# A change to a kernel

A Trainium2 kernel in Tile. Each change is traced through the code before it is run; then its result is given, and at the end why.

## The inputs

From the reference program:

~~~python
D_MODEL = 1024
BATCH = 1
SEQ = 1024
DEPTH = 2
N_META = 16
N_A_LAYERS = DEPTH // 2
N_B_LAYERS = DEPTH - N_A_LAYERS
POOL_WINDOWS = (2, 4, 8, 16)
N_POOL_GROUPS = len(POOL_WINDOWS)
POOL_GROUP_DIM = D_MODEL // N_POOL_GROUPS
HEAD_DIM = 64
N_Q_HEADS = D_MODEL // HEAD_DIM
N_KV_HEADS = max(1, N_Q_HEADS // 8)
GROUP = N_Q_HEADS // N_KV_HEADS
ATTN_DIM = N_Q_HEADS * HEAD_DIM
KV_DIM = N_KV_HEADS * HEAD_DIM
WINDOW = 128
BLOCK = 128
N_BUCKETS = 32
MAX_DISTANCE = 128
D_FF = (((8 * D_MODEL + 2) // 3 + 255) // 256) * 256
EPS = 1e-6
PAD_FRONT = (-N_META) % BLOCK
DEPTH_2 = 1
D_MIX = D_MODEL
D_A = D_MIX // 2
D_B = D_MIX - D_A
HEAD_A = 64
G_A = D_A // HEAD_A
HEAD_B = 64
H_B = D_B // HEAD_B
CHUNK = 128
DECAY_RANK = 64
ICLR_RANK = 64
LN_EPS = 1e-5
GN_EPS = 64e-5
ALPHA = (2 * DEPTH_2) ** 0.25
BETA = (8 * DEPTH_2) ** -0.25
N_COLS_A = 3 * D_A
N_COLS_B = 4 * D_B + DECAY_RANK + ICLR_RANK
N_COLS = N_COLS_A + N_COLS_B
_drawn_inputs = setup_inputs
def setup_inputs(seed=0):
    out = dict(first_inputs(seed))
    for name, value in second_inputs(seed + 1).items():
        if name != "x":
            out[name + "_2"] = value
    return out
def setup_inputs(seed=0):
    import zlib
    import numpy as np
    out = dict(_drawn_inputs(seed))
    spreads = {}
    factors = {'b_k': 24.984,
     'b_q': 3.522,
     'sinks': 8.0,
     'ln_v_g_2': 6.254,
     'ln_v_b_2': 28.554,
     'w_up_2': 4.854,
     'k_k_2': 25.876,
     'gn_g_2': 8.0,
     'gn_b_2': 42.921,
     'ln_b_2': 2.858,
     'b_spatial_2': 3.606}
    for name, (base, spread) in spreads.items():
        noise = np.random.default_rng([zlib.crc32(name.encode()), seed]).standard_normal(out[name].shape)
        drawn = base * np.exp(spread * noise) if base else spread * noise
        out[name] = __import__('jax').numpy.asarray(drawn.astype(out[name].dtype))
    for name, factor in factors.items():
        out[name] = (out[name] * factor).astype(out[name].dtype)
    return out
~~~

## The kernel

This version passes the check below. Parts that the changes do not touch are left out, as marked.

~~~python
import math
from contextlib import ExitStack
import numpy as np
import concourse.bass as bass
import concourse.tile as tile
from concourse import mybir
F32 = mybir.dt.float32
F32R = mybir.dt.float32r
AF = mybir.ActivationFunctionType
ALU = mybir.AluOpType
AX = mybir.AxisListType
PSUM = bass.MemoryType.PSUM
DRAM = bass.MemoryType.DRAM
D = 1024
KT = 8
T = 1024
NM = 16
TM = T + NM
DFF = 2816
NF = DFF // 128
EPS = 1e-6
NEG = -1e30
WINDOWS = (2, 4, 8, 16)
H0 = (((0, 264, 88), (264, 264, 88)), ((528, 512, 128),))
H1 = (((16, 512, 128),), ((528, 512, 128),))
HT = 528
NT = 67
WSETS = 4
ALPHA = 2.0 ** 0.25
LN_EPS = 1e-5
GN_EPS = 64e-5
CDEC = -0.5 * math.exp(-0.5)
# ... lines 33 to 45 left out
VEC, NVEC = _vec_layout()
def _col(v):
    return np.ascontiguousarray(v.reshape(-1, 128).T)
def host_arrays(x, meta_tokens, norm_mix_pre, norm_mix_post, norm_ffn_pre, norm_ffn_post, pool_w,
# ... lines 50 to 57 left out
    a["hs_tok"] = np.concatenate([np.zeros((16, D), np.float32), hs], axis=0)
    wgu = f(w_gate_up).reshape(2, KT, 128, 2, NF, 128)
    a["wgu"] = np.ascontiguousarray(wgu.transpose(0, 4, 3, 2, 1, 5)).reshape(2, 2 * NF, 128, 1024)
    a["wdn"] = np.ascontiguousarray(f(w_down).reshape(2, NF, 128, 1024))
    pw = f(pool_w)[0].reshape(4, 2, 128, 256)
    a["pw"] = np.ascontiguousarray(pw.transpose(2, 0, 1, 3)).reshape(128, 2048)
    cols = {}
    for nm, arr in (("mpre", norm_mix_pre), ("mpost", norm_mix_post), ("fpre", norm_ffn_pre), ("fpost", norm_ffn_post)):
# ... lines 66 to 78 left out
    for nm, arr in (("mu", mu_b_2), ("b_ada", b_ada_2), ("c", c_2), ("w0", w0_2), ("a0", a0_2), ("k_k", k_k_2),
                    ("k_a", k_a_2), ("r_k", r_k_2), ("gn_g", gn_g_2), ("gn_b", gn_b_2), ("lnv_g", ln_v_g_2),
                    ("lnv_b", ln_v_b_2), ("ln_g", ln_g_2), ("ln_b", ln_b_2)):
# ... lines 82 to 93 left out
    for nm, (o, w) in VEC.items():
# ... lines 95 to 97 left out
def const_arrays():
    c = {}
    band = np.zeros((2, 128, 4, 112), np.float32)
    for z in range(2):
        for i, w in enumerate(WINDOWS):
            for t in range(112):
                n = min(t + 1, w) if z == 0 else w
# ... lines 105 to 129 left out
WAIT = {
# ... lines 131 to 135 left out
VECTOR = {
# ... lines 137 to 142 left out
PRIO = 50
PRIO2 = 50
PRIO3 = 60
class Weights:
    def __init__(self, h, l):
        self.h, self.l = h, l
    def at(self, col):
        n = 1024 // len(self.h)
        i, c = col // n, col % n
        return self.h[i][:, c:c + 128], self.l[i][:, c:c + 128]
class K:
    def __init__(self, tc, A, out):
        self.tc, self.nc, self.A, self.out = tc, tc.nc, A, out
        self.t = 0.0
        self.events = set()
        self.res = dict(ring=1)
        self.threads = []
        self.nw = 0
        self.freed = []
        self.last = None
    def spawn(self, gen, prio=1):
        self.threads.append([gen, 0.0 + self.t, prio, None])
    def ready(self, th):
        w = th[3]
# ... lines 167 to 199 left out
    def can(self, th):
        w = th[3]
        return w[1] in self.events if w[0] == "ev" else self.res[w[1]] >= w[2]
    def eng(self, name, i, k):
        return self.nc.vector if VECTOR[name[:2]][i] >> k & 1 else self.nc.gpsimd
    def soon(self, n):
        return self.tc.high_priority(offset=n)
    def mm(self, out, lhsT, rhs, start=True, stop=True):
        n = 1
        for d in out.shape[1:]:
            n *= d
        m = out.shape[0]
        if lhsT.dtype == F32R:
            self.t += max(n / 2.25, 104.0 if m > 64 else 64.0) + 4
        elif m > 64:
            self.t += max(n / 0.6, 213.0)
        else:
            self.t += max(n / 0.87, 93.0 if m > 32 else 50.0)
        self.last = self.nc.tensor.matmul(out, lhsT, rhs, start=start, stop=stop).ins
    def tp(self, out, src, n=128):
        self.t += 107.0
        self.last = self.nc.tensor.transpose(out, src, self.eye[:n, :n]).ins
    def after(self, ins, what=None):
        self.tc.add_manual_dep(ins.ins, (what or self.last).name, mybir.DependencyInfo(mybir.DependencyClass.NoSync, mybir.DependencyReason.SCHED_ONLY), reason="after")
    def load(self, out, src):
        self.after(self.nc.sync.dma_start(out=out, in_=src))
    def mm3(self, ps, units, w, first=True, last=True):
        n = len(units)
        for i, (wt, col, u, v) in enumerate(units):
            a, b = wt.at(col)
            self.mm(ps[:, :w], a, u, first and i == 0, False)
            self.mm(ps[:, :w], a, v, False, False)
            self.mm(ps[:, :w], b, u, False, last and i == n - 1)
        yield 0
    def ht(self, name, dt=F32, shape=(HT,)):
        return self.ap.tile([128, *shape], dt, tag="t", name=name, bufs=NT)
    def tt(self, name, dt=F32):
        return self.ht(name, dt)[:, :512]
    def tiny(self, tag, name, w=8):
        return self.cp.tile([128, w], F32, tag=tag, name=name, bufs=3)
    def pg(self, name):
        return self.ps.tile([128, 512], F32, tag="g", name=name)
    def pss(self, name):
        return self.p2.tile([128, 512], F32, tag="s", name=name)
    def v(self, name, k):
        o, _ = VEC[name]
        return self.vecs[:, o + k:o + k + 1]
    def split_weight(self, src, name, gain=None, halves=False):
        nc = self.nc
        raw = self.wp.tile([128, 1024], F32, tag="wr", name=f"wr_{name}", bufs=2)
        if halves:
            h = [self.ht(f"wh{i}_{name}", F32R, (512,)) for i in range(2)]
            l = [self.ht(f"wl{i}_{name}", F32R, (512,)) for i in range(2)]
            dep = self.last
        else:
            h = [self.wp.tile([128, 1024], F32R, tag="wh", name=f"wh_{name}", bufs=WSETS)]
            l = [self.wp.tile([128, 1024], F32R, tag="wl", name=f"wl_{name}", bufs=WSETS)]
            self.nw += 1
            dep = self.freed[self.nw - WSETS - 1] if self.nw > WSETS else None
        ld = nc.sync.dma_start(out=raw if len(src.shape) == 2 else raw.rearrange("p (f c) -> p f c", f=src.shape[1]), in_=src)
        if dep is not None:
            self.after(ld, dep)
        n = 1024 // len(h)
        for i in range(len(h)):
            r = raw[:, n * i:n * i + n]
            if gain is None:
                nc.scalar.activation(out=h[i], in_=r, func=AF.Copy)
                nc.vector.tensor_tensor(out=l[i], in0=r, in1=h[i].bitcast(F32), op=ALU.subtract)
                continue
            for k in range(KT):
                c, g = slice(128 * k, 128 * k + 128), self.v(gain, k)
                nc.scalar.activation(out=h[i][:, c], in_=r[:, c], func=AF.Copy, scale=g)
                nc.vector.scalar_tensor_tensor(out=l[i][:, c], in0=r[:, c], scalar=g, in1=h[i][:, c].bitcast(F32), op0=ALU.mult, op1=ALU.subtract)
        return Weights(h, l)
    def done(self, n=1):
        self.freed += [self.last] * n
    def xunits(self, w, X, c0, n):
        s = slice(c0 - X["base"], c0 - X["base"] + n)
        return [(w, 128 * k, X["h"][k][:, s], X["l"][k][:, s]) for k in range(KT)]
    def stats_sum(self, sq, chunk, name, eps=EPS):
        _, w, ts = chunk
        ps = self.pss(f"st_{name}")
        for j in range(w // ts):
            self.mm(ps[:ts, j:j + 1], sq[:, j * ts:(j + 1) * ts], self.ones[:, 0:1])
        return self.stats_pow(ps, chunk, name, eps)
    def stats_pow(self, ps, chunk, name, eps):
        nc = self.nc
        _, w, ts = chunk
        nt = w // ts
        with self.soon(PRIO3 if "a0" in name else PRIO2):
            v = self.tiny("stv", f"stv_{name}", 4)
            nc.vector.tensor_scalar(out=v[:ts, :nt], in0=ps[:ts, :nt], scalar1=1.0 / D, scalar2=eps, op0=ALU.mult, op1=ALU.add)
            r = self.tiny("str", f"str_{name}", 4)
            nc.gpsimd.tensor_tensor(out=r[:ts, :nt], in0=v[:ts, :nt], in1=self.nhalf[:ts, :nt], op=ALU.pow)
            dg = self.tt(f"dg_{name}")
            nc.vector.tensor_copy(dg[:ts, :128 * nt].rearrange("p (a b) -> p a b", b=128), r[:ts, :nt].unsqueeze(2).to_broadcast([ts, nt, 128]))
        return dg
    def stats_spread(self, dg, chunk, name):
        _, w, ts = chunk
        pb = self.pss(f"sb_{name}")
        for j in range(w // ts):
            self.tp(pb[:, j * ts:(j + 1) * ts], dg[:ts, 128 * j:128 * j + 128], ts)
        rb = self.ht(f"rb_{name}")
        with self.soon(PRIO3 if "a0" in name else PRIO2):
            self.nc.scalar.activation(out=rb[:, :w], in_=pb[:, :w], func=AF.Copy)
        return rb
    def sq_add(self, acc, src, w, first, eng=None, pool=False):
        nc = self.nc
        if first:
            nc.scalar.activation(out=acc[:, :w], in_=src, func=AF.Square)
            return
        sq = self.tt("sq")
        if pool:
            nc.gpsimd.tensor_tensor(out=sq[:, :w], in0=src, in1=src, op=ALU.mult)
        else:
            nc.scalar.activation(out=sq[:, :w], in_=src, func=AF.Square)
        (eng or nc.gpsimd).tensor_tensor(out=acc[:, :w], in0=acc[:, :w], in1=sq[:, :w], op=ALU.add)
    def finish(self, y, sq, ch, ci, g_post, g_pre, src, dst, X):
        nc = self.nc
        c0, w, _ = ch
        nm = f"{X['name']}_{ci}"
        w_sum, w_spread, w_col, w_x, w_nsum, w_nspread = WAIT[X["name"][:2]]
        if "h" not in X:
            X["h"], X["l"] = [None] * KT, [None] * KT
            X["base"] = c0
        s = slice(c0 - X["base"], c0 - X["base"] + w)
        old = {}
        def fetch(k):
            if k < KT:
                old[k] = self.ht(f"old_{nm}_{k}")[:, :w]
                self.after(nc.sync.dma_start(out=old[k], in_=src[k][:, c0:c0 + w]))
        for k in range(3):
            fetch(k)
        yield w_sum
        dg = self.stats_sum(sq, ch, f"p{nm}")
        yield w_spread
        rb = self.stats_spread(dg, ch, f"p{nm}")
        mod = g_pre == "mod"
        late = not mod and "s" not in X
        sqn = None if mod else self.ht(f"sqn_{nm}")
        for k in range(KT):
            fetch(k + 3)
            hn = y[k][:, s]
            if not late and X["h"][k] is None:
                X["h"][k], X["l"][k] = self.ht(f"xh_{nm}_{k}", F32R), self.ht(f"xl_{nm}_{k}", F32R)
            nc.vector.scalar_tensor_tensor(out=hn, in0=hn, scalar=self.v(g_post, k), in1=rb[:, :w], op0=ALU.mult, op1=ALU.mult)
            self.eng(X["name"], 1, k).tensor_tensor(out=hn, in0=hn, in1=old.pop(k), op=ALU.add)
            nc.sync.dma_start(out=dst[k][:, c0:c0 + w], in_=hn)
            if not mod:
                self.sq_add(sqn, hn, w, k == 0, self.eng(X["name"], 2, k))
            if not late:
                xh, xl = X["h"][k][:, s], X["l"][k][:, s]
                if mod:
                    t = self.tt(f"md_{nm}_{k}")[:, :w]
                    nc.scalar.activation(out=t, in_=hn, func=AF.Identity, scale=self.mod[:, 8 + k:9 + k], bias=self.mod[:, k:k + 1])
                    nc.scalar.activation(out=xh, in_=t, func=AF.Copy)
                    nc.vector.tensor_tensor(out=xl, in0=t, in1=xh.bitcast(F32), op=ALU.subtract)
                else:
                    g = self.v(g_pre, k)
                    nc.scalar.activation(out=xh, in_=hn, func=AF.Copy, scale=g)
                    nc.vector.scalar_tensor_tensor(out=xl, in0=hn, scalar=g, in1=xh.bitcast(F32), op0=ALU.mult, op1=ALU.subtract)
            yield w_col * w
        yield w_x
        if not late:
            self.events.add(f"x{nm}")
        if mod:
            self.events.add(f"s{nm}")
            return
        yield w_nsum
        dg = self.stats_sum(sqn, ch, f"n{nm}")
        yield w_nspread
        sb = self.stats_spread(dg, ch, f"n{nm}")
        if not late:
            X["s"][ci] = sb
            self.events.add(f"s{nm}")
            return
# ... lines 376 to 390 left out
    def mixer0(self, Xs):
        nc, A = self.nc, self.A
        win = [self.ht(f"win{z}")[:, :448] for z in range(2)]
        xs, pwt, wins = [], [], []
        def fetch(j):
            n = 48 if j == 9 else 128
            t = [self.tt(f"xt{j}_{i}") for i in range(2)]
            for i in range(2):
                nc.sync.dma_start(out=t[i][:n], in_=A["hs_tok"][112 * j:112 * j + n, 512 * i:512 * i + 512])
            xs.append(t)
            if j < 2:
                nc.sync.dma_start(out=win[j], in_=A["c_win"][j])
        def scales(j):
            n = 48 if j == 9 else 128
            ss = self.tiny("ss", f"ss{j}", 2)
            for i in range(2):
# ... lines 407 to 411 left out
                else:
                    nc.scalar.activation(out=junk[:n, :512], in_=x, func=AF.Square, accum_out=ss[:n, i:i + 1])
            v = self.tiny("sv", f"sv{j}", 1)
            nc.vector.tensor_scalar(out=v[:n], in0=ss[:n, 0:1], scalar1=ss[:n, 1:2], scalar2=D * EPS, op0=ALU.add, op1=ALU.add)
# ... lines 416 to 418 left out
            nc.vector.tensor_scalar(out=wj[:n, :448], in0=win[j > 0][:n], scalar1=r[:n], scalar2=math.sqrt(D), op0=ALU.mult, op1=ALU.mult)
            wins.append(wj)
        def blocks(a, b):
            for j in range(a, b):
                if j + 2 < 10:
                    fetch(j + 2)
                scales(j)
                if j in (1, 2):
                    pwt.append(self.split_weight(A["pw"][:, 1024 * j - 1024:1024 * j], f"pw{j - 1}"))
                if j == 1:
                    nc.sync.dma_start(out=self.eye, in_=A["c_eye"])
# ... lines 430 to 433 left out
        def band(ch, nm, gi):
            c0, w, _ = ch
            r = []
            for kk in range(2):
                k = 2 * gi + kk
                ph, pl = self.ht(f"ph{nm}_{k}", F32R)[:, :w], self.ht(f"pl{nm}_{k}", F32R)[:, :w]
                ps = self.pss(f"pool{nm}_{k}")
                t = c0
                while t < c0 + w:
                    j, o = t // 112, t % 112
                    n = min(112 - o, c0 + w - t)
                    s = 48 if j == 9 else 128
                    self.mm(ps[:, t - c0:t - c0 + n], xs[j][k // 4][:s, 128 * (k % 4):128 * (k % 4) + 128], wins[j][:s, 112 * gi + o:112 * gi + o + n])
                    t += n
                g = self.v("g_mpre0", k)
                with self.soon(PRIO):
                    nc.scalar.activation(out=ph, in_=ps[:, :w], func=AF.Copy, scale=g)
                    nc.vector.scalar_tensor_tensor(out=pl, in0=ps[:, :w], scalar=g, in1=ph.bitcast(F32), op0=ALU.mult, op1=ALU.subtract)
                r.append((ph, pl))
            return r
        def product(y, ch, nm, s, gi, sp, sq):
            w = ch[1]
            for m in range(2):
                units = []
                for kk in range(2):
                    wi = 2 * gi + kk
                    units.append((pwt[wi // 4], 256 * (wi % 4) + 128 * m, *sp[kk]))
                po = self.pg(f"po{nm}_{gi}_{m}")
                yield from self.mm3(po, units, w)
                mt = 2 * gi + m
                if len(y) == mt:
                    y.append(self.ht(f"y0{nm[0]}_{mt}"))
                o = y[mt][:, s]
                nc.scalar.activation(out=o, in_=po[:, :w], func=AF.Copy, scale=self.v("pool_scale", mt))
                self.sq_add(sq, o, w, mt == 0, self.eng("a0", 0, mt), pool=mt % 4 == 3)
        def second_half():
            yield ("ev", "xa0A_1")
            yield 10000
            for j in range(5, 10):
                blocks(j, j + 1)
                yield 6000
            yield 9000
            ch, y, sq = H0[1][0], [], self.ht("sqy0_10")
            for i in range(2):
                sp = []
                for k in range(2):
                    sp.append(band(ch, "10", 2 * i + k))
                    yield 9000
                yield ("acq", "ring", 1)
                pwt[i] = self.split_weight(A["pw"][:, 1024 * i:1024 * i + 1024], f"pw{i}B")
                for k in range(2):
                    yield from product(y, ch, "10", slice(0, ch[1]), 2 * i + k, sp[k], sq)
                self.done()
                self.res["ring"] += 1
            self.spawn(self.finish(y, sq, ch, 0, "g_mpost0", "g_fpre0", A["xT"], self.hsd[0], Xs[1]))
        y = []
        for ci, ch in enumerate(H0[0]):
            nm = f"0{ci}"
            s = slice(ch[0] - H0[0][0][0], ch[0] - H0[0][0][0] + ch[1])
            sq = self.ht(f"sqy0_{nm}")
            sp = band(ch, nm, 0)
            for gi in range(4):
                nx = band(ch, nm, gi + 1) if gi < 3 else None
                yield from product(y, ch, nm, s, gi, sp, sq)
                sp = nx
            self.spawn(self.finish(y, sq, ch, ci, "g_mpost0", "g_fpre0", A["xT"], self.hsd[0], Xs[0]))
        self.done(2)
        self.spawn(second_half())
    def ffn(self, layer, X, chunks, tail, size=4):
        nc, A = self.nc, self.A
        nm = X["name"]
        base = chunks[0][0]
        acc = [None] * KT
        hid = {}
        def up(f):
            yield ("acq", "ring", 1)
            ws = {}
            def product(i, ci):
                c0, w, _ = chunks[ci]
                if ci == 0:
                    ws[i] = self.split_weight(A["wgu"][layer, 2 * f + i], f"{'gu'[i]}{nm}_{f}")
                p = self.pg(f"p{'gu'[i]}{nm}_{f}_{ci}")
                yield from self.mm3(p, self.xunits(ws[i], X, c0, w), w)
                if ci == len(chunks) - 1:
                    self.done()
                return p
            for ci, (c0, w, _) in enumerate(chunks):
                if f == 0:
                    yield ("ev", f"x{nm}_{ci}")
                pg = yield from product(0, ci)
                pu = yield from product(1, ci)
                if f == 0 and "s" in X:
                    yield ("ev", f"s{nm}_{ci}")
                g, u = self.tt("fg")[:, :w], self.tt("fu")[:, :w]
                o = slice(c0 - base, c0 - base + w)
                if "s" in X:
                    sb = X["s"][ci][:, :w]
                    with self.soon(PRIO):
                        nc.vector.tensor_tensor(out=g, in0=pg[:, :w], in1=sb, op=ALU.mult)
                        nc.scalar.activation(out=g, in_=g, func=AF.Silu)
                        nc.vector.tensor_tensor(out=u, in0=pu[:, :w], in1=sb, op=ALU.mult)
                    nc.vector.tensor_tensor(out=g, in0=g, in1=u, op=ALU.mult)
                else:
                    with self.soon(PRIO):
                        nc.scalar.activation(out=u, in_=pg[:, :w], func=AF.Tanh, scale=0.5)
                        nc.vector.scalar_tensor_tensor(out=g, in0=u, scalar=1.0, in1=pg[:, :w], op0=ALU.add, op1=ALU.mult)
                        nc.vector.scalar_tensor_tensor(out=g, in0=pu[:, :w], scalar=0.5, in1=g, op0=ALU.mult, op1=ALU.mult)
                if ci == 0:
                    hh, hl = hid[f] = [self.ht(f"h{n}{nm}_{f}", F32R) for n in "hl"]
                nc.scalar.activation(out=hh[:, o], in_=g, func=AF.Copy)
                nc.vector.tensor_tensor(out=hl[:, o], in0=g, in1=hh[:, o].bitcast(F32), op=ALU.subtract)
            self.res["ring"] += 1
        def add(m, ch, p, first):
            if acc[m] is None:
                acc[m] = self.ht(f"acc{nm}_{m}")
            o = acc[m][:, ch[0] - base:ch[0] - base + ch[1]]
            with self.soon(PRIO):
                if first:
                    nc.scalar.activation(out=o, in_=p[:, :ch[1]], func=AF.Copy)
                else:
                    nc.vector.tensor_tensor(out=o, in0=p[:, :ch[1]], in1=o, op=ALU.add)
            return o
        def down(fs, end=False):
            n = 8 // len(fs)
            sq = {}
            for mp in range(0, KT, n):
                yield ("acq", "ring", 1)
                src = A["wdn"][layer, fs[0]:fs[-1] + 1, :, 128 * mp:128 * (mp + n)].rearrange("f p c -> p f c")
                w = self.split_weight(src, f"d{nm}_{fs[0]}_{mp}")
                for m in range(mp, mp + n):
                    for ci, ch in enumerate(chunks):
                        c = slice(ch[0] - base, ch[0] - base + ch[1])
                        p = self.pg(f"pd{nm}_{fs[0]}_{m}_{ci}")
                        yield from self.mm3(p, [(w, 128 * (n * i + m - mp), hid[f][0][:, c], hid[f][1][:, c]) for i, f in enumerate(fs)], ch[1])
                        o = add(m, ch, p, fs[0] == 0)
                        if end:
                            if m == 0:
                                sq[ci] = self.ht(f"sqf{nm}_{ci}")
                            with self.soon(PRIO):
                                self.sq_add(sq[ci], o, ch[1], m == 0, self.eng(tail[-1]["name"], 0, m))
                self.done()
                self.res["ring"] += 1
            if end:
                for ci, ch in enumerate(chunks):
                    self.spawn(self.finish(acc, sq[ci], ch, ci, *tail))
        f = 0
        groups = []
        while f < NF:
            groups.append(list(range(f, min(f + size, NF))))
            f += size
        for f in groups[0]:
            yield from up(f)
        for g0, g1 in zip(groups, groups[1:]):
            yield from up(g1[0])
            yield from down(g0)
            for f in g1[1:]:
                yield from up(f)
        yield from down(groups[-1], True)
    def attention(self, h, X, Xn):
        nc, A, xp = self.nc, self.A, self.xp
        kh, kl, vt = self.kh, self.kl, self.vt
        q0, nq, _ = H1[h][0]
        nm = X["name"]
        if h == 0:
            yield ("ev", "at0")
        for ci in range(len(H0[h])):
            yield ("ev", f"s{nm}_{ci}")
        b8, pad, sink, rd = self.b8, self.pad, self.sink, self.rd
        vT = self.ht(f"vT{h}")
        if h == 0:
            vT0 = xp.tile([128, 128], F32, tag="vT0", name="vT0")
            for t in (kh, kl):
# ... lines 606 to 613 left out
        def kv_out(which, p, ch):
            c0, w, _ = ch
            o = slice(kb + c0, kb + c0 + w)
            if which == 0:
                t = self.tt("kvt")[:, :w]
                nc.vector.tensor_scalar(out=t, in0=p[:, :w], scalar1=0.125, scalar2=b8, op0=ALU.mult, op1=ALU.add)
                nc.scalar.activation(out=kh[:, o], in_=t, func=AF.Copy)
                nc.vector.tensor_tensor(out=kl[:, o], in0=t, in1=kh[:, o].bitcast(F32), op=ALU.subtract)
            else:
                nc.scalar.activation(out=vT[:, c0 - X["base"]:c0 - X["base"] + w], in_=p[:, :w], func=AF.Identity, bias=self.v("b_v", 0))
        for which, n2 in enumerate("kv"):
            yield ("acq", "ring", 1)
            w2 = self.split_weight(A["wkv"][which], f"{n2}{h}", "g_kv")
            for ch in H0[h]:
                p = self.pg(f"p{n2}_{ch[0]}")
                yield from self.mm3(p, self.xunits(w2, X, ch[0], ch[1]), ch[1])
                kv_out(which, p, ch)
            self.done()
# ... lines 632 to 634 left out
        for i in range(8):
            yield ("acq", "ring", 1)
            w2 = self.split_weight(A["wq"][i], f"q{i}{h}", "g_mpre1")
            p = self.pg(f"pq{i}{h}")
            yield from self.mm3(p, self.xunits(w2, X, q0, nq), nq)
            self.done()
            self.res["ring"] += 1
# ... lines 642 to 645 left out
        p = self.pss(f"pvt{h}")
        for j, src in enumerate(blocks[:4]):
            self.tp(p[:, 128 * j:128 * j + 128], src)
        j0 = 0 if h == 0 else 1
        nc.scalar.activation(out=vt[:, j0:j0 + 4], in_=p.rearrange("p (a b) -> p a b", b=128), func=AF.Copy)
# ... lines 651 to 654 left out
        def q_tiles(i):
            bias = xp.tile([128, 2, 256], F32, tag="bias", name=f"bias{i}{h}", bufs=2)
            src = bass.AP(tensor=rd.tensor, offset=127 + i * 128 * 384, ap=[[383, 128], [8 * 128 * 384, 2], [1, 256]])
            self.load(bias, src)
            qh, ql = self.ht(f"qh{i}{h}", F32R)[:, :nq], self.ht(f"ql{i}{h}", F32R)[:, :nq]
            t = qf[i][:, :nq]
            nc.scalar.activation(out=qh, in_=t, func=AF.Copy)
            nc.vector.tensor_tensor(out=ql, in0=t, in1=qh.bitcast(F32), op=ALU.subtract)
            qs[i] = (qh, ql, bias)
            qf[i] = None
        def cut(i):
            oh[i], ol[i] = self.ht(f"oh{i}{h}", F32R)[:, :nq], self.ht(f"ol{i}{h}", F32R)[:, :nq]
            o = o_t[i][:, :nq]
            nc.scalar.activation(out=oh[i], in_=o, func=AF.Copy)
            nc.vector.tensor_tensor(out=ol[i], in0=o, in1=oh[i].bitcast(F32), op=ALU.subtract)
        def attend(j):
            for n in range(j, 16, NTH):
# ... lines 672 to 677 left out
                l = xp.tile([128, 2, 2, 256], F32, tag="l", name=f"l{nm}", bufs=3)
                m = self.tiny("am", f"am{nm}", 4)
                pq = [self.pss(f"qk{nm}_{e}") for e in range(2)]
                for bb in range(2):
# ... lines 682 to 684 left out
                    masked = h == 0 and b == 0
                    for x, (u, v) in enumerate(((qh, kh), (qh, kl), (ql, kh))):
                        for e in range(2):
                            pa = slice(64 * e, 64 * e + 64)
                            self.mm(pq[e][:, 256 * bb:256 * bb + 256], u[pa, qsl], v[pa, ks], x == 0, x == 2 and not masked)
                    if masked:
                        for e in range(2):
                            self.mm(pq[e][:, :256], self.ones[64 * e:64 * e + 1, :], pad[64 * e:64 * e + 1, :], False, True)
                for bb in range(2):
                    for e in range(2):
# ... lines 695 to 747 left out
        NTH = 3
# ... lines 749 to 760 left out
        O = dict(h=oh, l=ol, base=q0)
        y = []
        sq = self.ht(f"sqo{h}")
        for m in range(8):
            yield ("acq", "ring", 1)
            w2 = self.split_weight(A["wo"][m], f"wo{m}{h}")
            p = self.pg(f"po{m}{h}")
            yield from self.mm3(p, self.xunits(w2, O, q0, nq), nq)
            self.done()
            self.res["ring"] += 1
            y.append(self.ht(f"yo{m}{h}"))
            o = y[m][:, :nq]
            nc.scalar.activation(out=o, in_=p[:, :nq], func=AF.Identity, bias=self.v("b_o", m))
# ... lines 774 to 776 left out
    def biases(self):
        nc, A, xp = self.nc, self.A, self.xp
        self.b8 = self.cp.tile([128, 1], F32, name="b8")
        nc.vector.tensor_scalar(out=self.b8, in0=self.v("b_k", 0), scalar1=0.125, scalar2=None, op0=ALU.mult)
        hot = xp.tile([128, 512], F32, tag="bias", name="hot", bufs=2)[:32, :384]
        self.after(nc.scalar.dma_start(out=hot, in_=A["c_hot"]))
        relb = self.cp.tile([32, 16], F32, name="relb")
        self.after(nc.scalar.dma_start(out=relb, in_=A["rel_bias"]))
        band = xp.tile([128, 512], F32, tag="bias", name="band", bufs=2)[:16, :384]
        self.after(nc.scalar.dma_start(out=band, in_=A["c_band"]))
        self.pad = xp.tile([65, 256], F32, tag="pad", name="pad")
        for e in range(2):
            self.after(nc.scalar.dma_start(out=self.pad[64 * e:64 * e + 1], in_=A["c_pad"]))
        self.sink = self.cp.tile([128, 16], F32, name="sink")
        self.after(nc.scalar.dma_start(out=self.sink, in_=A["sinks"].to_broadcast([128, 16])))
# ... lines 792 to 795 left out
        self.rd = self.dp.tile([16, 128, 384], F32, name="reld")
        nc.scalar.dma_start(out=self.rd, in_=band.unsqueeze(1).to_broadcast([16, 128, 384]))
    def modulation(self):
        nc, A = self.nc, self.A
        yield 60000
        yield from self.biases()
        self.mod = self.cp.tile([128, 24], F32, name="mod")
        sc = self.cp.tile([128, 8], F32, name="silu_c")
        o, _ = VEC["c"]
        nc.scalar.activation(out=sc, in_=self.vecs[:, o:o + 8], func=AF.Silu)
        md = self.dp.tile([6, 512], F32, name="modd")
        for i in range(3):
            acc = self.xp.tile([128, 1024], F32, tag="l", name=f"moda{i}", bufs=3)
            for k in range(8):
                raw = self.xp.tile([128, 1024], F32, tag="l", name=f"ada{k}_{i}", bufs=3)
                self.after(nc.scalar.dma_start(out=raw, in_=A["w_ada"][k, i]))
                if k == 0:
                    nc.vector.tensor_scalar(out=acc, in0=raw, scalar1=sc[:, k:k + 1], scalar2=None, op0=ALU.mult)
                else:
                    nc.vector.scalar_tensor_tensor(out=acc, in0=raw, scalar=sc[:, k:k + 1], in1=acc, op0=ALU.mult, op1=ALU.add)
                yield 9000
            for j in range(2):
                ps = self.pss(f"mod{i}{j}")
                self.mm(ps[0:1, :], self.ones[:, 0:1], acc[:, 512 * j:512 * j + 512])
                row = self.tt(f"modr{i}{j}")
                nc.scalar.activation(out=row[0:1, :], in_=ps[0:1, :], func=AF.Copy)
                nc.scalar.dma_start(out=md[2 * i + j:2 * i + j + 1, :], in_=row[0:1, :])
        nc.scalar.dma_start(out=self.mod, in_=md.rearrange("a (b p) -> p (a b)", p=128))
        o, n = VEC["b_ada"]
        nc.vector.tensor_tensor(out=self.mod, in0=self.mod, in1=self.vecs[:, o:o + n], op=ALU.add)
        nc.vector.tensor_scalar(out=self.mod[:, 8:16], in0=self.mod[:, 8:16], scalar1=1.0, scalar2=None, op0=ALU.add)
        self.events.add("at0")
    def consts2(self):
        nc, A, rp = self.nc, self.A, self.rp
        def ld(name, key, shape):
            t = rp.tile(shape, F32, name=name, bufs=1)
            nc.sync.dma_start(out=t, in_=A[key])
            return t
# ... lines 834 to 836 left out
        d = rp.tile([128, 29], F32, name="derived", bufs=1)
        o, _ = VEC["mu"]
        nc.vector.tensor_scalar(out=d[:, 0:17], in0=self.vecs[:, o:o + 17], scalar1=-1.0, scalar2=1.0, op0=ALU.mult, op1=ALU.add)
        o, _ = VEC["k_a"]
        nc.vector.tensor_scalar(out=d[:, 17:21], in0=self.vecs[:, o:o + 4], scalar1=-1.0, scalar2=1.0, op0=ALU.mult, op1=ALU.add)
        o, _ = VEC["w0"]
# ... lines 843 to 847 left out
        self.shp = rp.tile([128, 17], F32, name="shp", bufs=1)
    def gemm2(self, src, h, X, name):
        c0, n, _ = H1[h][0]
        yield ("acq", "ring", 1)
        w = self.split_weight(src, name)
        p = self.pg(f"p{name}")
        yield from self.mm3(p, self.xunits(w, X, c0, n), n)
        self.done()
        self.res["ring"] += 1
        return p
# ... lines 858 to 876 left out
    def gmlp_gemm(self, which, m, h, X):
        nc, rp = self.nc, self.rp
        n2 = f"g{'uvg'[which]}{m}{h}"
        p = yield from self.gemm2(self.A["win"][4 * which + m], h, X, n2)
        t = self.tt(f"s{n2}")
        if which < 2:
            nc.scalar.activation(out=t, in_=p, func=AF.Gelu_apprx_tanh)
        else:
            nc.scalar.activation(out=t, in_=p, func=AF.Tanh, scale=0.5)
            nc.vector.scalar_tensor_tensor(out=t, in0=t, scalar=1.0, in1=p, op0=ALU.add, op1=ALU.mult)
        nc.sync.dma_start(out=self.gd[h][which, m], in_=t)
        self.events.add(n2)
    def gmlp(self, h, ms=range(4)):
        nc = self.nc
        for m in ms:
            nm = f"{m}_{h}"
            yield ("ev", f"gv{m}{h}")
            yield ("ev", f"gu{m}{h}")
            yield ("ev", f"gg{m}{h}")
            yield ("acq", "TG"[h], 6)
# ... lines 897 to 902 left out
            for e in range(2):
                self.mm(pc[64 * e:64 * e + 64, :128], self.ones[:, :64], wsp[:, e])
            C = wc[:, 256:384]
            for e in range(2):
# ... lines 907 to 921 left out
            sq = self.tt(f"gq{nm}")
            nc.scalar.activation(out=sq, in_=xc, func=AF.Square)
            sm2 = self.tiny("gs2", f"gs2{nm}")
            nc.vector.reduce_sum(out=sm2, in_=sq.rearrange("p (a d) -> p a d", d=64), axis=AX.X)
# ... lines 926 to 946 left out
    def rwkv(self, p, h):
        nc, rp = self.nc, self.rp
        nm = f"{p}_{h}"
# ... lines 950 to 962 left out
        wup = rp.tile([128, 128], F32, tag="wup", name=f"wup{nm}", bufs=2)
        self.load(wup, self.A["wup"][:, pr])
        sq = tl("kq")
        nc.scalar.activation(out=sq, in_=k, func=AF.Square, scale=self.v("k_k", p))
        yield 7500
        pz, pa = self.pss(f"zw{nm}"), self.pss(f"za{nm}")
# ... lines 969 to 974 left out
        for c in range(8):
            Lc = L[:, 64 * c:64 * c + 64]
            nc.vector.tensor_tensor_scan(out=Lc, data0=self.ones[:, :64], data1=Lc, initial=0.0, op0=ALU.mult, op1=ALU.add)
        nc.scalar.activation(out=E, in_=L, func=AF.Exp)
        nc.scalar.activation(out=L, in_=L, func=AF.Exp, scale=-1.0)
        nc.vector.tensor_scalar(out=a, in0=a, scalar1=0.5, scalar2=0.5, op0=ALU.mult, op1=ALU.add)
        ps = self.pss(f"kt{nm}")
# ... lines 982 to 995 left out
        if own:
            AR = [tl(f"AR{g}_", 2, 4, 64) for g in range(2)]
        else:
            yield ("acq", "AR", 1)
            AR = [rp.tile([128, 2, 4, 64], F32, tag="AR", name=f"AR{g}_{nm}", bufs=6) for g in range(2)]
        BK = [tl(f"BK{par}_", 4, 2, 64) for par in range(2)]
# ... lines 1002 to 1007 left out
        pcol = rp.tile([128, 8], F32, tag="pcol", name=f"pcol{nm}", bufs=3)
# ... lines 1009 to 1021 left out
        W = [[tl(f"W{e}{g}_", 4, 128) for g in range(2)] for e in range(2)]
# ... lines 1023 to 1025 left out
        for g in range(2):
            pq = [self.pss(f"A{nm}_{g}{e}") for e in range(2)]
            for e in range(2):
                for j in range(4):
                    c = 4 * g + j
                    pe = slice(64 * e, 64 * e + 64)
                    self.mm(pq[e][:, 128 * j:128 * j + 128], BK[c % 2][pe, c // 2].rearrange("p s t -> p (s t)"), AR[g][pe, :, j])
            for e, ps in enumerate(pq):
                p4 = ps.rearrange("p (c r x) -> p r c x", r=2, x=128)
                for par in range(2):
# ... lines 1036 to 1042 left out
        nd = self.dp.tile([64, 256], F32, name=f"nd{nm}")
# ... lines 1044 to 1048 left out
        sm3 = lambda n2: rp.tile([64, 16, 16], F32, tag=n2, name=f"{n2}{nm}", bufs=1)
# ... lines 1050 to 1057 left out
        for src, dst, n2 in ((Xm, Un, "ud"), (pd, Tn, "td")):
            ud = self.dp.tile([64, 256], F32, name=f"{n2}{nm}")
            nc.sync.dma_start(out=ud, in_=src.rearrange("p a b -> p (a b)"))
            dv = dst.rearrange("p (q t) -> p q t", t=64)
            for par in range(2):
# ... lines 1063 to 1073 left out
        HV = [tl(f"HV{par}_", 4, 2, 64) for par in range(2)]
        ps = self.pss(f"vt{nm}")
# ... lines 1076 to 1089 left out
        F = [tl(f"F{g}_", 2, 2, 128) for g in range(2)]
        pf = []
        for g in range(2):
            ps = self.pss(f"F{nm}_{g}")
            p4 = ps.rearrange("p (c e x) -> p c e x", e=2, x=128)
            for j in range(2):
                self.tp(p4[:, j, :, 0:64], AR[g][:, 0, 2 * j:2 * j + 2].rearrange("p c t -> p (c t)"))
            pf.append((ps, p4))
        yield 2000
        for g in range(2):
# ... lines 1100 to 1114 left out
        def units(fn):
            for e in range(2):
                for cp in range(4):
                    for par in range(2):
                        fn(e, cp, par, slice(64 * par, 64 * par + 64))
        v4 = lambda ps: ps.rearrange("p (e c t) -> p e c t", e=2, t=64)
        U, Tm = v4(Un), v4(Tn)
        ps = self.pss(f"P1{nm}")
# ... lines 1123 to 1134 left out
        ps = self.pss(f"P2{nm}")
# ... lines 1136 to 1143 left out
        ps = self.pss(f"U6{nm}")
# ... lines 1145 to 1151 left out
        G = Tn.rearrange("p (c e t) -> p c e t", e=2, t=64)
# ... lines 1153 to 1167 left out
        QM = [tl(f"QM{par}_", 4, 128) for par in range(2)]
# ... lines 1169 to 1181 left out
        S = rp.tile([128, 9, 64], F32, tag="S", name=f"S{nm}", bufs=2)
# ... lines 1183 to 1197 left out
        if h == 0:
            s0 = rp.tile([128, 64], F32, name=f"S0_{p}", bufs=1)
# ... lines 1200 to 1202 left out
        py = [self.pss(f"y{nm}_{e}") for e in range(2)]
# ... lines 1204 to 1222 left out
        yq = self.tt(f"yq{nm}")
        nc.scalar.activation(out=yq, in_=yt, func=AF.Square)
        v8 = self.tiny("v8", f"v8{nm}")
        nc.vector.reduce_sum(out=v8, in_=yq.rearrange("p (a d) -> p a d", d=64), axis=AX.X)
# ... lines 1227 to 1232 left out
        ps = self.pss(f"yo{nm}")
# ... lines 1234 to 1239 left out
        self.after(nc.sync.dma_start(out=sg, in_=self.qd[h][12 + p]))
# ... lines 1241 to 1271 left out
    def cut(self, t, name):
        nc = self.nc
        x = [self.ht(f"oc{i}{name}", F32R)[:, :512] for i in range(2)]
        nc.scalar.activation(out=x[0], in_=t, func=AF.Copy)
        nc.vector.tensor_tensor(out=x[1], in0=t, in1=x[0].bitcast(F32), op=ALU.subtract)
        return x
    def fetch_od(self, k, h):
        t = self.ht(f"or{k}_{h}")[:, :512]
        self.after(self.nc.sync.dma_start(out=t, in_=self.od[h][k]))
        return t
    def out_first(self):
        nc, A = self.nc, self.A
        for k in range(KT):
            yield ("ev", f"od{k}_0")
        yield ("acq", "T", 28)
        hl = []
        for k in range(KT):
            hl.append(self.cut(self.fetch_od(k, 0), f"{k}_0"))
        yield 6000
        y, ysum = [], self.ht("ysum0")[:, :512]
        for m in range(KT):
            yield ("acq", "ring", 1)
            w = self.split_weight(A["wout"][m], f"wo2{m}_0")
            p = self.pg(f"po2{m}_0")
            yield from self.mm3(p, [(w, 128 * k, *hl[k]) for k in range(KT)], 512)
            self.done()
            self.res["ring"] += 1
            t, o = self.ht(f"xr{m}_0")[:, :512], self.ht(f"yo2{m}_0")[:, :512]
            self.after(nc.sync.dma_start(out=t, in_=self.hsd[3][m, :, NM:NM + 512]))
            with self.soon(PRIO):
                nc.scalar.activation(out=o, in_=p, func=AF.Copy, scale=self.mod[:, 16 + m:17 + m])
            nc.vector.scalar_tensor_tensor(out=o, in0=t, scalar=ALPHA, in1=o, op0=ALU.mult, op1=ALU.add)
            y.append((m, o))
            if m:
                nc.gpsimd.tensor_tensor(out=ysum, in0=y[0][1] if m == 1 else ysum, in1=o, op=ALU.add)
        self.res["T"] += 16
        self.spawn(self.final(y, 0, 512, ysum, 12))
    def out_second(self):
        nc, A = self.nc, self.A
        ms = (4, 6, 7, 5, 0, 1, 2, 3)
        hl, w = [], {}
        yield ("acq", "T", 18)
        for k in range(7):
            yield ("ev", f"od{k}_1")
            hl.append(self.cut(self.fetch_od(k, 1), f"{k}_1"))
        yield ("acq", "T", 16)
        for i, m in enumerate(ms):
            w[m] = self.split_weight(A["wout"][m], f"wo2{m}_1", halves=i >= 4)
        yield 3782
        ysum = self.ht("ysum1")
        yt = [self.ht(f"yo2{m}_1") for m in range(KT)]
        for c in (0, 256):
            y, st = [], {}
            units = lambda m, q: [(w[m], 128 * k, hl[k][0][:, c:c + 256], hl[k][1][:, c:c + 256]) for k in q]
            ps = {}
            if c == 0:
                for m in ms[:3]:
                    ps[m] = self.pg(f"po2{m}_1_{c}")
                    yield from self.mm3(ps[m], units(m, range(7)), 256, True, False)
                yield ("ev", "od7_1")
                with self.soon(PRIO):
                    hl.append(self.cut(self.fetch_od(7, 1), "7_1"))
            for i, m in enumerate(ms):
                if m in ps:
                    p = ps[m]
                    yield from self.mm3(p, units(m, (7,)), 256, False, True)
                else:
                    p = self.pg(f"po2{m}_1_{c}")
                    yield from self.mm3(p, units(m, range(KT)), 256)
                t = self.ht(f"xr{m}_1_{c}")[:, :256]
                self.after(nc.sync.dma_start(out=t, in_=self.hsd[3][m, :, NM + 512 + c:NM + 768 + c]))
# ... lines 1343 to 1346 left out
                with self.soon(PRIO):
                    nc.scalar.activation(out=o, in_=p[:, :256], func=AF.Copy, scale=self.mod[:, 16 + m:17 + m])
                    nc.vector.scalar_tensor_tensor(out=o, in0=t, scalar=ALPHA, in1=o, op0=ALU.mult, op1=ALU.add)
                y.append((m, o))
                if i:
                    nc.gpsimd.tensor_tensor(out=s, in0=y[0][1] if i == 1 else s, in1=o, op=ALU.add)
# ... lines 1353 to 1356 left out
    def tail_step(self, i, m, p, t, o, y, ysum, st):
        nc = self.nc
        gate = self.mod[:, 16 + m:17 + m]
        buf = lambda tag: self.ht(f"tail_{tag}")[:, :256]
        def add(k):
# ... lines 1362 to 1364 left out
            s = st["q"][:, 256 * (k % 2):256 * (k % 2) + 256]
            nc.scalar.activation(out=s, in_=z, func=AF.Square)
            if k == 0:
                st["z"], st["s"] = z, s
# ... lines 1369 to 1379 left out
        else:
            with self.soon(100):
                nc.vector.scalar_tensor_tensor(out=t, in0=t, scalar=ALPHA, in1=st["c"], op0=ALU.mult, op1=ALU.subtract)
                nc.vector.scalar_tensor_tensor(out=o, in0=p[:, :256], scalar=gate, in1=t, op0=ALU.mult, op1=ALU.add)
        y.append((m, o))
        if i == 3:
            pc = self.pss("cl")
            self.mm(pc[:, :256], self.ones, ysum)
            st["c"] = buf("k")
            nc.scalar.activation(out=st["c"], in_=pc[:, :256], func=AF.Copy, scale=1.0 / 384)
# ... lines 1390 to 1396 left out
    def tail_end(self, y, st):
        nc = self.nc
        ch = (0, 256, 128)
        pm, pv = self.pss("ml")[:, :256], self.pss("vl")[:, :256]
        self.mm(pm, self.ones, st["z"], True, False)
        self.mm(pm, self.ones, y[6][1], False, False)
        self.mm(pv, self.ones, st["s"], True, False)
        sq67 = self.ht("sql67")
        s = [sq67[:, 256 * k:256 * k + 256] for k in (0, 1)]
        for k in (0, 1):
            nc.scalar.activation(out=s[k], in_=y[6 + k][1], func=AF.Square)
        self.mm(pv, self.ones, s[0], False, False)
        self.mm(pm, self.ones, y[7][1], False, True)
        self.mm(pv, self.ones, s[1], False, True)
        sq, mean = self.tt("vl2"), self.tt("mean768")
# ... lines 1412 to 1423 left out
    def final(self, y, c0, n, ysum, held=0):
# ... lines 1425 to 1430 left out
        sq = self.tt(f"sql{c0}")
# ... lines 1432 to 1439 left out
    def ln_out(self, y, dg, c0, n):
        nc = self.nc
        rb = self.stats_spread(dg, (0, n, 128), f"ln{c0}")[:, :n]
        for i, (m, x) in enumerate(y):
            if c0 == 768 and i in (2, 5):
                nc.gpsimd.tensor_tensor(out=x, in0=x, in1=rb, op=ALU.mult)
                nc.scalar.activation(out=x, in_=x, func=AF.Identity, bias=self.v("ln_b", m), scale=self.v("ln_g", m))
            else:
                nc.vector.scalar_tensor_tensor(out=x, in0=x, scalar=self.v("ln_g", m), in1=rb, op0=ALU.mult, op1=ALU.mult)
                nc.scalar.activation(out=x, in_=x, func=AF.Identity, bias=self.v("ln_b", m))
            nc.sync.dma_start(out=self.out[m, :, c0:c0 + n], in_=x)
    def main(self):
        nc, tc, A = self.nc, self.tc, self.A
        X = {n + e: dict(name=n + e) for n in ("a0", "b0", "a1", "b1") for e in "AB"}
        X["a0A"]["s"] = {}
        self.xp = self.cx.enter_context(tc.tile_pool(name="mix", bufs=1))
        self.kh, self.kl = [self.xp.tile([128, 640], F32R, tag=n, name=n) for n in ("kh", "kl")]
        self.vt = self.xp.tile([128, 640], F32, tag="vt", name="vt").rearrange("p (a b) -> p a b", b=128)
# ... lines 1458 to 1466 left out
    def attentions(self, X):
        yield from self.attention(0, X["b0A"], X["a1A"])
        yield from self.attention(1, X["b0B"], X["a1B"])
        self.cx.close()
        self.rp = self.cx.enter_context(self.tc.tile_pool(name="rw", bufs=1))
        self.consts2()
        self.S0 = {}
        self.res.update(early=1, AR=3, S=2, T=NT - 52)
        self.spawn(self.out_first(), -1)
        yield from self.second(0, X["b1A"])
    def build(self):
        nc, tc = self.nc, self.tc
        with ExitStack() as ctx:
            P = lambda name, bufs, c=ctx, **k: c.enter_context(tc.tile_pool(name=name, bufs=bufs, **k))
# ... lines 1481 to 1489 left out
            self.vecs = cp.tile([128, NVEC], F32, name="vecs")
            self.eye = cp.tile([128, 128], F32, name="eye")
            self.ones = cp.tile([128, 128], F32, name="ones")
            nc.vector.memset(self.ones, 1.0)
            self.nhalf = cp.tile([128, 8], F32, name="nhalf")
            nc.vector.memset(self.nhalf, -0.5)
            self.hsd = [self.dp.tile([KT, 128, TM], F32, name=f"hsd{i}") for i in range(4)]
            self.od = [self.dp.tile([KT, 128, 512], F32, name=f"od{h}") for h in range(2)]
            self.qd = [self.dp.tile([17, 128, 512], F32, name=f"qd{h}") for h in range(2)]
            self.gd = [self.dp.tile([3, 4, 128, 512], F32, name=f"gd{h}") for h in range(2)]
            self.spawn(self.main(), 0)
            self.run()
IN_ORDER = ["xT", "hs_tok", "wgu", "wdn", "pw", "vecs", "wkv", "wq", "wo", "sinks", "rel_bias", "w_ada", "win", "wout", "wup", "wsp", "bsp",
            "c_win", "c_eye", "c_hot", "c_band", "c_pad", "c_m64", "c_blk", "c_caus"]
def kernel(**inputs):
# ... lines 1505 to 1509 left out
    arrays, A = {}, {}
    for name in IN_ORDER:
        arrays[f"in_{name}_dram"] = a[name]
        A[name] = nc.dram_tensor(f"in_{name}_dram", a[name].shape, F32, kind="ExternalInput").ap()
    out = nc.dram_tensor("out_0_dram", (KT, 128, T), F32, kind="ExternalOutput").ap()
# ... lines 1515 to 1520 left out
~~~

## The check

Each version is built for the chip and then run in the instruction-level simulator with its race detector on. The run must end, and the outputs must be finite and agree with the reference within bounds. A version can fail by a data race, a semaphore race, a deadlock, NaN or inf, wrong values, a read of memory that it has not written, or a refusal by the build. The simulator fills memory that was never written with NaN and refuses most reads of bytes that still belong to an earlier tile. Tile gives a tile its slot at its first write; tiles of one tag take their slots in the order in which the code first writes them, while other ready work may be reordered; a deadlock over slots is found when the kernel is built. The race detector takes semaphore waits and drains, with what follows from them, as order. Queue order serves between TensorE's matmuls and transposes, except in the row-tile case below; on another engine it does not order a compute instruction's write after an earlier compute instruction's read, whatever the distance. It also counts as data races, when nothing orders them, two engines on one PSUM bank and 32-partition quadrant, reads included; two matmuls from different row tiles of one tiling mode into one bank and quadrant; and two Pool instructions in which different Q7 cores both read or both write the same 16 partitions, the cores being counted from each operand's start partition. A wait on an engine's compute instruction covers its earlier compute instructions. Most reads of SBUF or PSUM bytes last written under another tensor's name are refused, padding included.

## Change 1, to the kernel above

~~~diff
--- before.py
+++ after.py
@@ -255,7 +255,7 @@
             h = [self.wp.tile([128, 1024], F32R, tag="wh", name=f"wh_{name}", bufs=WSETS)]
             l = [self.wp.tile([128, 1024], F32R, tag="wl", name=f"wl_{name}", bufs=WSETS)]
             self.nw += 1
-            dep = self.freed[self.nw - WSETS - 1] if self.nw > WSETS else None
+            dep = self.freed[self.nw - WSETS - 1] if self.nw > WSETS else self.last
         ld = nc.sync.dma_start(out=raw if len(src.shape) == 2 else raw.rearrange("p (f c) -> p f c", f=src.shape[1]), in_=src)
         if dep is not None:
             self.after(ld, dep)
@@ -279,8 +279,10 @@
     def stats_sum(self, sq, chunk, name, eps=EPS):
         _, w, ts = chunk
         ps = self.pss(f"st_{name}")
+        sqs = sq if isinstance(sq, list) else [sq]
         for j in range(w // ts):
-            self.mm(ps[:ts, j:j + 1], sq[:, j * ts:(j + 1) * ts], self.ones[:, 0:1])
+            for i, q in enumerate(sqs):
+                self.mm(ps[:ts, j:j + 1], q[:, j * ts:(j + 1) * ts], self.ones[:, 0:1], i == 0, i == len(sqs) - 1)
         return self.stats_pow(ps, chunk, name, eps)
     def stats_pow(self, ps, chunk, name, eps):
         nc = self.nc
@@ -305,6 +307,10 @@
         return rb
     def sq_add(self, acc, src, w, first, eng=None, pool=False):
         nc = self.nc
+        if isinstance(acc, list):
+            acc.append(self.ht("sqk")[:, :w])
+            nc.scalar.activation(out=acc[-1], in_=src, func=AF.Square)
+            return
         if first:
             nc.scalar.activation(out=acc[:, :w], in_=src, func=AF.Square)
             return
@@ -336,7 +342,7 @@
         rb = self.stats_spread(dg, ch, f"p{nm}")
         mod = g_pre == "mod"
         late = not mod and "s" not in X
-        sqn = None if mod else self.ht(f"sqn_{nm}")
+        sqn = None if mod else [] if X["name"] == "a0A" else self.ht(f"sqn_{nm}")
         for k in range(KT):
             fetch(k + 3)
             hn = y[k][:, s]
@@ -490,7 +496,7 @@
         for ci, ch in enumerate(H0[0]):
             nm = f"0{ci}"
             s = slice(ch[0] - H0[0][0][0], ch[0] - H0[0][0][0] + ch[1])
-            sq = self.ht(f"sqy0_{nm}")
+            sq = []
             sp = band(ch, nm, 0)
             for gi in range(4):
                 nx = band(ch, nm, gi + 1) if gi < 3 else None
@@ -505,23 +511,24 @@
         base = chunks[0][0]
         acc = [None] * KT
         hid = {}
-        def up(f):
+        def up(*fs):
             yield ("acq", "ring", 1)
             ws = {}
-            def product(i, ci):
+            def product(f, i, ci):
                 c0, w, _ = chunks[ci]
                 if ci == 0:
-                    ws[i] = self.split_weight(A["wgu"][layer, 2 * f + i], f"{'gu'[i]}{nm}_{f}")
+                    ws[f, i] = self.split_weight(A["wgu"][layer, 2 * f + i], f"{'gu'[i]}{nm}_{f}")
                 p = self.pg(f"p{'gu'[i]}{nm}_{f}_{ci}")
-                yield from self.mm3(p, self.xunits(ws[i], X, c0, w), w)
+                yield from self.mm3(p, self.xunits(ws[f, i], X, c0, w), w)
                 if ci == len(chunks) - 1:
                     self.done()
                 return p
-            for ci, (c0, w, _) in enumerate(chunks):
+            for ci, f in [(ci, f) for ci in range(len(chunks)) for f in fs]:
+                c0, w, _ = chunks[ci]
                 if f == 0:
                     yield ("ev", f"x{nm}_{ci}")
-                pg = yield from product(0, ci)
-                pu = yield from product(1, ci)
+                pg = yield from product(f, 0, ci)
+                pu = yield from product(f, 1, ci)
                 if f == 0 and "s" in X:
                     yield ("ev", f"s{nm}_{ci}")
                 g, u = self.tt("fg")[:, :w], self.tt("fu")[:, :w]
@@ -539,7 +546,8 @@
                         nc.vector.scalar_tensor_tensor(out=g, in0=u, scalar=1.0, in1=pg[:, :w], op0=ALU.add, op1=ALU.mult)
                         nc.vector.scalar_tensor_tensor(out=g, in0=pu[:, :w], scalar=0.5, in1=g, op0=ALU.mult, op1=ALU.mult)
                 if ci == 0:
-                    hh, hl = hid[f] = [self.ht(f"h{n}{nm}_{f}", F32R) for n in "hl"]
+                    hid[f] = [self.ht(f"h{n}{nm}_{f}", F32R) for n in "hl"]
+                hh, hl = hid[f]
                 nc.scalar.activation(out=hh[:, o], in_=g, func=AF.Copy)
                 nc.vector.tensor_tensor(out=hl[:, o], in0=g, in1=hh[:, o].bitcast(F32), op=ALU.subtract)
             self.res["ring"] += 1
@@ -581,7 +589,9 @@
         while f < NF:
             groups.append(list(range(f, min(f + size, NF))))
             f += size
-        for f in groups[0]:
+        n = len(chunks)
+        yield from up(*range(n))
+        for f in groups[0][n:]:
             yield from up(f)
         for g0, g1 in zip(groups, groups[1:]):
             yield from up(g1[0])
~~~

### Trace

**Step 1. The diff in order.**
- `split_weight`: while `self.nw <= WSETS`, `dep` becomes `self.last`, not None. Touches only the order of the raw load (tag "wr").
- `stats_sum`: accepts a list; several matmuls accumulate into each column of one "s" bank.
- `sq_add`: for a list, appends a fresh "t" tile holding the square.
- `finish`: `sqn` is `[]` for "a0A".
- `mixer0`, first half: `sq = []` per chunk.
- `up(*fs)`: several f share one ring hold, with chunks outermost; weights are keyed `ws[f, i]`.
- `hid[f]` is fetched by key for every chunk.
- Start of the groups: `up(*range(n))`, then `groups[0][n:]`.

**Step 2. The new `dep`.** Can `self.last` be a bad instruction? It is None in `__init__`, and `if dep is not None` guards that. For pw0 and pw1, the first splits, it is None or an earlier PE instruction. For nw = 3 and 4 it is the last matmul already traced. That matmul precedes the load in the code and cannot read the weight about to be loaded, so the edge points backward. It is NoSync and replaces no data wait. No cycle arises from this edge.

**Step 3. Weight slots.** `up(0, 1)` holds four sets at once with WSETS = 4. Trips for a0A, with H0[0] of two chunks:
- mixer0: pw0, pw1, nw = 2; `self.done(2)` makes `freed` length 2.
- (ci 0, f 0): g0 nw = 3, u0 nw = 4. These take slots 2 and 3.
- (ci 0, f 1): g1 nw = 5, `freed[0]`; u1 nw = 6, `freed[1]`. Both entries exist. Slots 0 and 1 belonged to pw0 and pw1, whose last first-half matmuls are already traced.
- (ci 1, f 0): no split; done for g0, then u0, giving `freed` 3 and 4.
- (ci 1, f 1): done for g1, then u1, giving 5 and 6.
- `up(2)`: nw = 7 reads `freed[2]`, the end of g0, whose slot it takes.

The done order equals the split order, g0, u0, g1, u1. Could another thread split in between? `second_half` begins with `yield ("ev", "xa0A_1")` and takes `("acq", "ring", 1)` before its split, while `up` keeps the ring until after its loop. The index and slots match exactly, with no spare set.

**Step 4. Waiting while holding the ring.** At (ci 1, f 0) the thread waits for `xa0A_1` with the ring held. That event comes from `finish` of chunk 1, whose printed lines acquire no ring. The event `sa0A_0` is awaited after pg and pu of f 0 and is also added by `finish`. It needs "s" banks, while pg and pu occupy "g" tiles. For f = 1 the guard `f == 0` skips the waits, but f 0 precedes f 1 within each chunk, so `X["s"][ci]` is already set. No circular wait appears.

**Step 5. PSUM accumulation in `stats_sum`.** Does `start` in a later column damage an earlier one? w = 264, ts = 88, so j = 0, 1, 2. For j = 0, i = 0 starts and i = 1 to 7 add on partitions 0 to 87, column 0. Then j = 1 starts and clears the bits of the bank over three quadrants. The Trainium skill's PSUM page says that such a start clears bits, not data, and that where a bit is clear the next matmul without a start overwrites. Column 0 is finished by then. There is no yield inside the loops, so groups are not interleaved. Each later matmul for a column finds that column's bit set by i = 0. The M = 88 rounding marks partitions 88 to 95, but `stats_pow` reads only `ps[:ts, :nt]`. For a single tile, i = 0 is both first and last, as before.

**Step 6. List contents.** Does each list hold eight complete tiles at use? In mixer0, gi 0 to 3 and m 0 to 1 give mt = 0 to 7, one append each, before `spawn(finish)`. Each chunk makes its own list, captured by its own finish. `sq_add` stores `self.ht("sqk")[:, :w]` and ACT writes all 264 columns; the stationary slices cover columns 0 to 263. In `finish`, k = 0 to 7 append eight before `stats_sum(sqn, ...)`. The sum of the eight equals the old accumulation. `late` is false for a0A because `X["a0A"]["s"] = {}`, so the unprinted tail of `finish` is not reached with a list. `second_half` still passes a tile. The repeated name "sqk" resembles the existing "sq", "fg" and "fu".

**Step 7. The "t" slots, NT = 67.** Growth is up to 8 tiles per live list, plus hid[1] earlier. Live ranges in code order:
- Chunk 1 of mixer0 with chunk 0 waiting: xs[2..6] 10, wins and win 4, y 8, two lists 16, bands 8, old 3: 49.
- Finish of chunk 0 in its loop beside late mixer work: its first list is gone; sqn 8, xh and xl 16, old 4, rb 1, y 8, second list 8, and xs, wins and bands 22 give 67 if every piece peaked together.

They do not peak together. When the second list nears eight, `band` for gi = 3 is the last, so only 4 band tiles remain, and the first halves of xs[2], xs[3] are no longer read. The real figure is near 61.
- Finish of chunk 1 in its loop: y 8, xs[4..6] 6, wins and win 2, X 16, sqn lists 16, old 4, rb and sb 2, hid 4, fg and fu 2: 60.

After these statistics the lists are dead. `second_half` waits for `xa0A_1` and another 10000 before adding blocks. The interleaving depends on `WAIT` and `ready`, partly unprinted, so this estimate is not a proof. The printed live ranges fit.

**Step 8. `hid` and slices.** With chunks outermost, f 0 writes columns 0 to 263 of hid[0], then f 1 those of hid[1]. At ci = 1, `hh, hl = hid[f]` selects the right pair and `o` is 264 to 527. Both are complete before `down(g0)`, traced after up(0..3) and up(4). The old local hh and hl would have mixed f here; the keyed lookup closes that.

**Step 9. Group coverage.** For two chunks `groups[0] = [0,1,2,3]` gives up(0,1), up(2), up(3). For one chunk it gives up(0), then 1, 2, 3 as before. A `size` below 2 would repeat f = 1, but the calls in `main` are unprinted and the default is 4.

**Step 10. Engines.** The new squares are ACT reads of SBUF y tiles written earlier under the same names. Vector later rewrites hn in place, and Tile tracks that write after read. PE reads fp32 SBUF tiles, which is legal. The removed adds take their own dependencies with them.

**Step 11. Forecast.** No fault was found. The riskiest access is the split of g1 into the fourth-back weight slot, closed by `self.done(2)` before the ffn and the ring held through `up`. Slot pressure on "t" is the residual risk. The version is expected to pass.

Verdict before the run: it passes the check (chance of passing: 85 in 100).

### Result

The version passed the check.

## Why change 1 passed

A near version read memory that it had not written, or went out of bounds:

~~~text
RuntimeError: Attempt to read data for sbuf tensor hha0A_0_825 (id: 188) accessed memory that's uninitialized
~~~

From that version to this one:

~~~diff
--- before.py
+++ after.py
@@ -547,5 +547,6 @@
                         nc.vector.scalar_tensor_tensor(out=g, in0=pu[:, :w], scalar=0.5, in1=g, op0=ALU.mult, op1=ALU.mult)
                 if ci == 0:
-                    hh, hl = hid[f] = [self.ht(f"h{n}{nm}_{f}", F32R) for n in "hl"]
+                    hid[f] = [self.ht(f"h{n}{nm}_{f}", F32R) for n in "hl"]
+                hh, hl = hid[f]
                 nc.scalar.activation(out=hh[:, o], in_=g, func=AF.Copy)
                 nc.vector.tensor_tensor(out=hl[:, o], in0=g, in1=hh[:, o].bitcast(F32), op=ALU.subtract)
~~~

The change turns the loop into `for ci, f in [(ci, f) for ci in range(len(chunks)) for f in fs]`. For a0A, with two chunks and `up(0, 1)`, the trips as (ci, f) are (0, 0), (0, 1), (1, 0), (1, 1). The pair of hidden tiles for an f is made only at `ci == 0`, but it is filled over both chunks: columns 0 to 263, then 264 to 527.

The near version bound `hh, hl` only when it made the pair. At (1, 0) those locals still named the tiles of f 1. The second-chunk values of f 0 therefore went into hid[1] and were overwritten at (1, 1). Columns 264 to 527 of hid[0] were never written. `down` passes `hid[f][0][:, c]` to the matmul for every chunk, so its second chunk reads them. The message names `hha0A_0_825` as uninitialized, which is the high part of f 0.

`hh, hl = hid[f]`, outside the `if`, selects the right pair on each trip. The code decides this: a Python local keeps its last binding.

The four weight sets also fit. Products finish in the order g0, u0, g1, u1 in which they were split, and `self.done(2)` has already recorded the two pool weights. In `stats_sum`, each column's sum ends before the next column starts. By the Trainium skill's PSUM page, that start clears only bits, so the finished column keeps its data.

On a chip. No chip run of this version is shown, and a pass in the simulator leaves that open.

The trace in hindsight. The forecast was right. Step 8 decided the place that the near version broke: it follows the columns of both chunks and says that the old locals would have mixed f. Step 3 closes the weight slots by index, nw = 5, 6 and 7 against `freed[0]`, `[1]` and `[2]`, and step 5 closes the PSUM sums. Step 7 is an estimate: its sums of 49, 67 and 60 add up, but the live ranges behind them rest on left-out lines and on `WAIT` and `ready`. The pass settles that the "t" slots cause no deadlock at NT = 67. Step 9 left the `size` values in `main` open; the result shows no fault from them. Step 11 ranked the weight slot above the hidden tiles.

To carry over. When a loop nest is turned so that an outer pass revisits several items, check every local bound only on the first pass, and confirm that it is fetched again by key for each item.
